# Pacing of the sync queue's first bulk loads in a ReLU and row-sum kernel in raw Bass

A Trainium2 kernel in raw Bass, reviewed for correctness before it was run.

## The reference

~~~python
import numpy as np
def setup_inputs():
    batch, seq, dim = 32, 512, 1024
    return {
        "x": np.random.randn(batch, seq, dim).astype(np.float32),
    }
def reference(x: np.ndarray) -> np.ndarray:
    relu_x = np.maximum(x, 0)
    return np.sum(relu_x, axis=-1).astype(np.float32)
import numpy as _np_drawn
_drawn = setup_inputs
def setup_inputs():
    _np_drawn.random.seed(29391719)
    return _drawn()
~~~

## The kernel before

This version passed the check below.

~~~python
import concourse.bass as bass
from concourse import mybir
P = 128
D = 1024
BIG = 16
NB = 3
REGIONS = [1, 111, 16]
CHUNKS = [[(0, 0, 1), (1, 0, 15)]] + [[(1, 16 * c + 15, 16)] for c in range(6)]
ACT_STEPS = [[16], [7, 9], [7, 9], [7, 9], [4, 5, 7], [3, 4, 5]]
DVE_STEPS = [[4, 5, 7], [7, 4, 5], [7, 4, 5], [7, 4, 5], [4, 5, 7], [3, 4, 5]]
TAIL = [8, 4, 2]
CUT = 912
HEAD = 256
def kernel_body(
    nc: bass.Bass,
    x: bass.AP,
    out: bass.AP,
):
    fp32 = mybir.dt.float32
    ALU = mybir.AluOpType
    AF = mybir.ActivationFunctionType
    X = mybir.AxisListType.X
    B, S, _ = x.shape
    J = B * S // P
    NBIG = len(CHUNKS)
    assert BIG * NBIG + sum(TAIL) + 2 == J == sum(REGIONS)
    xr = x.rearrange("b s d -> (b s) d")
    of = out.rearrange("b s -> (b s)")
    start = [sum(REGIONS[:i]) for i in range(len(REGIONS))]
    xv = [
        xr[P * s : P * (s + n), :].rearrange("(p j) d -> p j d", p=P)
        for s, n in zip(start, REGIONS)
    ]
    ov = [of[P * s : P * (s + n)].rearrange("(p j) -> p j", p=P) for s, n in zip(start, REGIONS)]
    buf = nc.alloc_sbuf_tensor("buf", [P, NB, BIG, D], fp32)
    w = D - CUT
    seam = nc.alloc_sbuf_tensor("seam", [P, 2 + w + HEAD + 2], fp32)
    res = nc.alloc_sbuf_tensor("res", [P, J], fp32)
    turned = nc.alloc_sbuf_tensor("turned", [P, 32], fp32)
    n_in = NBIG + len(TAIL) + 3
    s_in = [nc.alloc_semaphore(f"s_in{i}") for i in range(n_in)]
    s_act = nc.alloc_semaphore("s_act")
    s_dve = nc.alloc_semaphore("s_dve")
    s_fact = nc.alloc_semaphore("s_fact")
    s_fdve = nc.alloc_semaphore("s_fdve")
    s_half = nc.alloc_semaphore("s_half")
    s_seam = nc.alloc_semaphore("s_seam")
    s_last = nc.alloc_semaphore("s_last")
    s_turn = nc.alloc_semaphore("s_turn")
    s_store = nc.alloc_semaphore("s_store")
    s_out = nc.alloc_semaphore("s_out")
    sp, act, dve = nc.sync, nc.scalar, nc.vector
    NTWO = len(ACT_STEPS)
    done = [sum(map(len, DVE_STEPS[: c + 1])) for c in range(NTWO)]
    tb = NBIG % NB
    code = nc.main_func.blocks[0].instructions
    arrival = next(
        i
        for i, ins in enumerate(code)
        if ins.engine == mybir.EngineType.SP and type(ins).__name__ == "InstDrain"
    )
    for c in range(NBIG + 1):
        if c >= NB:
            sp.wait_ge(s_dve, done[c - NB])
        if c < NBIG:
            i = 0
            for g, j, n in CHUNKS[c]:
                sp.dma_start(
                    out=buf[:, c % NB, i : i + n, :], in_=xv[g][:, j : j + n, :]
                ).then_inc(s_in[c], 16)
                i += n
                if c == 0:
                    code.insert(arrival, code.pop())
                    arrival += 1
    r = 0
    tail = []
    for i, n in enumerate(TAIL):
        sp.dma_start(out=buf[:, tb, r : r + n, :], in_=xv[-1][:, r : r + n, :]).then_inc(
            s_in[NBIG + i], 16
        )
        tail.append((r, n, s_in[NBIG + i]))
        r += n
    rows = xv[-1].rearrange("p j d -> p (j d)")[:, r * D : (r + 2) * D]
    flat = buf[:, tb, r : r + 2, :].rearrange("p j d -> p (j d)")
    first, second, third = [(0, CUT), (D + D // 2, 2 * D), (D + HEAD, D + D // 2)]
    for k, (lo, hi) in enumerate((first, second, third)):
        sp.dma_start(out=flat[:, lo:hi], in_=rows[:, lo:hi]).then_inc(
            s_in[NBIG + len(TAIL) + k], 16
        )
    sp.dma_start(out=seam[:, 2 : 2 + w + HEAD], in_=rows[:, CUT : D + HEAD]).then_inc(s_seam, 16)
    sp.wait_ge(s_turn, 1)
    sp.dma_start(
        out=of[0:P].rearrange("(k q) -> k q", q=32), in_=turned[0:P:32, 0:32]
    ).then_inc(s_store, 16)
    sp.wait_ge(s_fact, 1)
    sp.wait_ge(s_fdve, 1)
    sp.wait_ge(s_in[-1], 16)
    sp.dma_start(out=ov[1][:, :], in_=res[:, start[1] : start[2]]).then_inc(s_store, 16)
    def on_act(t, acc):
        return act.activation(t, t, AF.Relu, accum_out=acc)
    def on_dve(t, acc):
        return dve.tensor_scalar(
            out=t, in0=t, scalar1=0.0, scalar2=None, op0=ALU.max, op1=ALU.add, accum_out=acc
        )
    def row(c, i):
        return buf[:, c % NB, i, :], res[:, c * BIG + i : c * BIG + i + 1]
    k = 0
    for c in range(NTWO):
        alone = BIG - sum(ACT_STEPS[c])
        act.wait_ge(s_in[c], 16 * len(CHUNKS[c]))
        r = 0
        ready = []
        for n in ACT_STEPS[c]:
            t = buf[:, c % NB, r : r + n, :]
            act.activation(t, t, AF.Relu).then_inc(s_act, 1)
            k += 1
            ready += [k] * n
            r += n
        for i in range(BIG - alone // 2, BIG):
            on_act(*row(c, i))
        if alone:
            dve.wait_ge(s_in[c], 16 * len(CHUNKS[c]))
            for i in range(BIG - alone, BIG - alone // 2):
                on_dve(*row(c, i))
        r = seen = 0
        for n in DVE_STEPS[c]:
            if ready[r + n - 1] > seen:
                seen = ready[r + n - 1]
                dve.wait_ge(s_act, seen)
            dve.tensor_reduce(
                out=res[:, c * BIG + r : c * BIG + r + n],
                in_=buf[:, c % NB, r : r + n, :],
                axis=X,
                op=ALU.add,
            ).then_inc(s_dve, 1)
            r += n
        if c == 1:
            dve.wait_ge(s_dve, done[c])
            dve.transpose(out=turned[:, :], in_=res[:, 0:32]).then_inc(s_turn, 1)
    j0 = NBIG * BIG
    for c in range(NTWO, NBIG):
        act.wait_ge(s_in[c], 16 * len(CHUNKS[c]))
        dve.wait_ge(s_in[c], 16 * len(CHUNKS[c]))
        for i in range(BIG):
            ins = (on_act if i % 2 else on_dve)(*row(c, i))
            if i >= BIG - 2:
                ins.then_inc(s_fact if i % 2 else s_fdve, 1)
    for r, n, s in tail:
        act.wait_ge(s, 16)
        dve.wait_ge(s, 16)
        for i in range(r, r + n):
            f = on_act if (i - r) % 2 else on_dve
            f(buf[:, tb, i, :], res[:, j0 + i : j0 + i + 1])
    lo, hi = first
    act.wait_ge(s_in[-3], 16)
    dve.wait_ge(s_in[-3], 16)
    on_act(flat[:, lo : CUT // 2], seam[:, 0:1]).then_inc(s_half, 1)
    on_dve(flat[:, CUT // 2 : hi], seam[:, 1:2]).then_inc(s_half, 1)
    k = 2 + w
    lo, hi = second
    act.wait_ge(s_in[-2], 16)
    on_act(flat[:, lo:hi], seam[:, k + HEAD : k + HEAD + 1]).then_inc(s_seam, 1)
    lo, hi = third
    dve.wait_ge(s_in[-1], 16)
    on_dve(flat[:, lo:hi], seam[:, k + HEAD + 1 : k + HEAD + 2]).then_inc(s_seam, 1)
    act.wait_ge(s_seam, 16 + 2)
    act.wait_ge(s_half, 2)
    on_act(seam[:, 0:k], res[:, J - 2 : J - 1]).then_inc(s_last, 1)
    dve.wait_ge(s_seam, 16 + 2)
    on_dve(seam[:, k : k + HEAD + 2], res[:, J - 1 : J]).then_inc(s_last, 1)
    sp.wait_ge(s_last, 2)
    sp.dma_start(out=ov[-1][:, :], in_=res[:, start[-1] : J]).then_inc(s_out, 16)
    sp.wait_ge(s_store, 16 * (len(REGIONS) - 1))
    sp.wait_ge(s_out, 16)
_INS = ['x']
_OUTS = [((32, 512), 'float32')]
def kernel(**inputs):
    import numpy as _np
    import concourse.bacc as _bacc
    from concourse import mybir as _mybir
    from concourse.bass_utils import run_bass_kernel_spmd as _run
    nc = _bacc.Bacc("TRN2", target_bir_lowering=False, num_devices=1)
    arrays, args = {}, []
    for name in _INS:
        a = _np.ascontiguousarray(inputs[name])
        if a.dtype.kind in "iu":
            a = a.astype(_np.int64)
        arrays[f"in_{name}_dram"] = a
        args.append(nc.dram_tensor(f"in_{name}_dram", a.shape, _mybir.dt.from_np(a.dtype), kind="ExternalInput").ap())
    for i, (shape, dtype) in enumerate(_OUTS):
        dt = _mybir.dt.from_np(_np.dtype(dtype))
        args.append(nc.dram_tensor(f"out_{i}_dram", shape, dt, kind="ExternalOutput").ap())
    kernel_body(nc, *args)
    r = _run(nc, [arrays], core_ids=[0])
    got = tuple(r.results[0][f"out_{i}_dram"] for i in range(len(_OUTS)))
    return got[0]
~~~

## The change

The kernel streams 16384 rows of 1024 floats through three SBUF slots, clips them at zero and sums each row, with ScalarE and VectorE sharing the work. The first chunk is loaded by two DMAs hoisted ahead of the start-up drain: one row per partition, then fifteen. The change makes the sync engine wait on the first chunk's semaphore before it issues the second chunk's load. The opening transfers then have the DMA engines to themselves, and the compute engines can start sooner.

~~~diff
--- before.py
+++ after.py
@@ -59,8 +59,10 @@
         for i, ins in enumerate(code)
         if ins.engine == mybir.EngineType.SP and type(ins).__name__ == "InstDrain"
     )
     for c in range(NBIG + 1):
+        if c == 1:
+            sp.wait_ge(s_in[0], 16)
         if c >= NB:
             sp.wait_ge(s_dve, done[c - NB])
         if c < NBIG:
             i = 0
~~~

## The check

The check is the build for the chip, then a run in the instruction-level simulator with its race detector on. The run must end, and the outputs must be finite and agree with the reference within bounds. The ways it can end:

A. it passes
B. a data race: two accesses to the same memory (SBUF, PSUM or DRAM) that nothing orders, a PSUM bank conflict among them
C. a semaphore race: a wait that different increments can meet, or an increment or clear that is not ordered with a wait and can change what the wait sees
D. deadlock or hang: instructions wait on each other for ever, whether the build finds the cycle, the simulator stops, or the run times out
E. NaN or inf turns up in an output or on the way
F. wrong values: finite, but they differ from the reference by more than the check allows
G. a read of memory that was never written or still holds another tile's data, or an access out of bounds
H. the build refuses the kernel: no space, an operand or instruction that the hardware rules do not allow, or a check of the builder such as low-precision accumulation
I. the chip stops the program with an error

## The review, before the run

**The new wait, counted.** The change adds `if c == 1: sp.wait_ge(s_in[0], 16)`. `CHUNKS[0]` is `[(0, 0, 1), (1, 0, 15)]`, so the loop body issues two DMAs at c = 0. Each carries `.then_inc(s_in[c], 16)`, so `s_in[0]` ends at 32. The consumers know this: `act.wait_ge(s_in[c], 16 * len(CHUNKS[c]))` asks for 32 at c = 0, and the VectorE wait does the same where that engine reads raw rows. The new wait asks for 16, half the total.

**What can meet 16.** The first DMA moves 128 × 4 KiB = 512 KiB and the second 7.5 MiB. Both leave the SP queue back to back, with no wait between them. Both have 128 partitions outermost, so each is spread over 16 DMA engines.

The Trainium skill's page "DMA: Bandwidth & Descriptors" says that completion is not FIFO per issuing engine. It also says that with two DMAs in flight on one semaphore, a threshold at the first one's count can be filled partly by the second. So 16 may mean the first DMA, the second, or a mixture. The author probably means "the small load has landed", but nothing enforces that. A race detector that asks which increments release a wait finds two unordered candidates.

**Do the other waits share this?** No.
- `s_half` waits for 2 of 2, `s_last` for 2 of 2, `s_seam` for 16 + 2 of 18, and `s_store` for 32 of 32. Each has unordered producers but waits for the whole sum.
- `s_act` and `s_dve` have intermediate thresholds, but each is raised by a single engine in program order.
- Every other `s_in[i]` has exactly one DMA.

The new line is the only partial wait on a semaphore with several DMAs in flight.

**Data consequences.** None are visible. After the wait SP loads chunks 1 and 2 into slots 1 and 2, which nothing has used. ScalarE and VectorE still wait for 32 before touching slot 0. Early release changes timing but not values, so a memory race or wrong numbers is unlikely.

**Deadlock.** Both DMAs on `s_in[0]` sit ahead of the wait in SP's stream, moved there by `code.insert(arrival, code.pop())`. That pop happens only at c = 0, directly after each DMA, so the new wait is not picked up by it. The count reaches 32 without help from another engine, and SP always proceeds.

**Slot reuse.** For c ≥ 3, `sp.wait_ge(s_dve, done[c - NB])` is unchanged. `done` is the running sum of `DVE_STEPS` lengths: 3, 6, 9, 12, 15, 18. Rows that ScalarE sums alone and the slot hand-overs are as in the version that passed.

**Shapes and space.** 112 + 14 + 2 = 128 = J, and the regions 1 + 111 + 16 agree. `buf` takes 192 KiB per partition, and `seam`, `res` and `turned` add about 2 KiB, within the usable 208 KiB. The change touches no operand.

**Uninitialised reads and numerics.** The seam's partial sums, the transpose of `res[:, 0:32]` and the stores are unchanged. Values still go through max with zero and an fp32 sum, so NaN has no new source.

**Least trusted place.** `sp.wait_ge(s_in[0], 16)`. It would be sound with 32, or with a semaphore of its own for the one-row load. The remaining doubt is whether the detector treats two DMAs of one queue as ordered, or ignores a wait on which no data depends. In either case the kernel would pass.

Chances: A 0.16, B 0.03, C 0.77, D 0.01, E 0.005, F 0.01, G 0.005, H 0.005, I 0.005.

Forecast: C.

## The result

The version failed with a semaphore race.

~~~text
SemaphoreRace: SP (I-52) waits for semaphore $100 s_in0 >= 16, which can be met by SP (I-49) (incremented it to 16) and also by SP (I-50) (incremented it to 32): on hardware the wait may pass after either.
~~~

## The repair

A later version passed the same check. Against the failing version:

~~~diff
--- before.py
+++ after.py
@@ -39,6 +39,7 @@
     turned = nc.alloc_sbuf_tensor("turned", [P, 32], fp32)
     n_in = NBIG + len(TAIL) + 3
     s_in = [nc.alloc_semaphore(f"s_in{i}") for i in range(n_in)]
+    s_row = nc.alloc_semaphore("s_row")
     s_act = nc.alloc_semaphore("s_act")
     s_dve = nc.alloc_semaphore("s_dve")
     s_fact = nc.alloc_semaphore("s_fact")
@@ -60,8 +61,6 @@
         if ins.engine == mybir.EngineType.SP and type(ins).__name__ == "InstDrain"
     )
     for c in range(NBIG + 1):
-        if c == 1:
-            sp.wait_ge(s_in[0], 16)
         if c >= NB:
             sp.wait_ge(s_dve, done[c - NB])
         if c < NBIG:
@@ -69,7 +68,7 @@
             for g, j, n in CHUNKS[c]:
                 sp.dma_start(
                     out=buf[:, c % NB, i : i + n, :], in_=xv[g][:, j : j + n, :]
-                ).then_inc(s_in[c], 16)
+                ).then_inc(s_in[c] if i or c else s_row, 16)
                 i += n
                 if c == 0:
                     code.insert(arrival, code.pop())
@@ -106,10 +105,11 @@
         )
     def row(c, i):
         return buf[:, c % NB, i, :], res[:, c * BIG + i : c * BIG + i + 1]
+    act.wait_ge(s_row, 16)
     k = 0
     for c in range(NTWO):
         alone = BIG - sum(ACT_STEPS[c])
-        act.wait_ge(s_in[c], 16 * len(CHUNKS[c]))
+        act.wait_ge(s_in[c], 16)
         r = 0
         ready = []
         for n in ACT_STEPS[c]:
@@ -121,7 +121,7 @@
         for i in range(BIG - alone // 2, BIG):
             on_act(*row(c, i))
         if alone:
-            dve.wait_ge(s_in[c], 16 * len(CHUNKS[c]))
+            dve.wait_ge(s_in[c], 16)
             for i in range(BIG - alone, BIG - alone // 2):
                 on_dve(*row(c, i))
         r = seen = 0
@@ -141,8 +141,8 @@
             dve.transpose(out=turned[:, :], in_=res[:, 0:32]).then_inc(s_turn, 1)
     j0 = NBIG * BIG
     for c in range(NTWO, NBIG):
-        act.wait_ge(s_in[c], 16 * len(CHUNKS[c]))
-        dve.wait_ge(s_in[c], 16 * len(CHUNKS[c]))
+        act.wait_ge(s_in[c], 16)
+        dve.wait_ge(s_in[c], 16)
         for i in range(BIG):
             ins = (on_act if i % 2 else on_dve)(*row(c, i))
             if i >= BIG - 2:
~~~

## Which parts matter

Each of these was run through the same check:

- only the part of the repair at lines 42 to 42 (from `s_act = nc.alloc_semaphore("s_act")`) of the failing version: failed with a semaphore race, as before
- only the part of the repair at lines 63 to 64 (from `if c == 1:`) of the failing version: passed the check
- only the part of the repair at lines 112 to 112 (from `act.wait_ge(s_in[c], 16 * len(CHUNKS[c]))`) of the failing version: read memory that it had not written, or went out of bounds ("RuntimeError: Attempt to read data for sbuf tensor buf (id: 6) accessed memory that's partially uninitialized")
- only the part of the repair at lines 124 to 145 (from `dve.wait_ge(s_in[c], 16 * len(CHUNKS[c]))`) of the failing version: failed with a semaphore race, as before

## Why

**The fault.** The change adds these lines to SP's load loop:

`if c == 1:`
`sp.wait_ge(s_in[0], 16)`

`CHUNKS[0]` is `[(0, 0, 1), (1, 0, 15)]`, so the pass at c = 0 issues two DMAs, and each carries `.then_inc(s_in[c], 16)`. Nothing else increments `s_in[0]`, so its total is 32, and SP never waits between the two DMAs. A threshold of 16 is half the total.

**The message.** `s_in0` has only these two increments, so I-49 and I-50 are the two loads of chunk 0, and I-52 carries the new wait. In the simulated run, I-49 brought the count to 16 and I-50 brought it to 32. The two completions are not ordered, so 16 does not say which load has landed. The report is about the meaning of the wait. No memory race was reported.

**What the repair does.** It deletes the two lines. It also gives the one-row load its own semaphore through `.then_inc(s_in[c] if i or c else s_row, 16)`, adds `act.wait_ge(s_row, 16)`, and turns every `16 * len(CHUNKS[c])` into 16.

**What the part runs decide.**
- Deleting the wait alone passed. The result is the version before the change. This is a cure: the ambiguous wait is gone, and no memory access depended on it. The price is the pacing. Chunk 1's load no longer waits for any part of chunk 0, and the repair does not restore that in another form.
- Allocating `s_row` alone failed as before, because nothing uses it.
- The part from line 124 to 145 alone failed as before. Those lines do not change any number. They serve chunks with `alone` above zero, which is only c = 5 (3 + 4 + 5 = 12 of 16 rows), and c = 6. Both chunks have one DMA, so `16 * len(CHUNKS[c])` was already 16.
- Changing only the ScalarE wait at line 112 failed with a read of partially uninitialized `buf`. At c = 0 that wait drops from 32 to 16 while both loads still increment `s_in[0]`. `ACT_STEPS[0]` is `[16]`, so the first activation reads all sixteen rows. With 16 counted, the one-row load may be all that has landed, and the other fifteen rows may still be on their way. This is the same half-count, now placed where data depends on it.

The semaphore split is therefore not needed for this check. It is consistent only as a set: ScalarE's two waits of 16, on `s_row` and `s_in[0]`, together ask for what the single wait of 32 asked for. The new `then_inc` line without the lower ScalarE threshold would leave `s_in[0]` at 16 against a wait for 32, which by the count never ends (not run).

**What is not settled.** Two ways to keep the pacing were not run: `sp.wait_ge(s_row, 16)` in place of the bad wait once the split is in, and `sp.wait_ge(s_in[0], 32)`. The second waits for the whole of chunk 0 and so is a different pacing. No run shows whether either gains time.

## On a chip

On a chip the harm would be to timing only: the Trainium skill's page "DMA: Bandwidth & Descriptors" says the engines of two DMAs in flight on one semaphore can fill the lower count together, so SP could issue chunk 1's load before the one-row load has fully landed. By the code no data would be wrong, since that load writes slot 1, not used before, and ScalarE still waits for 32 before it reads chunk 0. This was not run on a chip.

## The review in hindsight

The forecast was right. The deciding step was to count increments against the threshold: `s_in[0]` ends at 32 and the new wait asks for 16, with both loads issued back to back. Checking the other semaphores for a partial wait with several producers then isolated this line. The judgement that nothing depends on the early release fits the run in which deleting the wait alone passed.

Two details are loose. The review says the VectorE wait "does the same where that engine reads raw rows" and that "ScalarE and VectorE still wait for 32 before touching slot 0". At c = 0 `alone` is zero, so VectorE never waits on `s_in[0]`. It is ordered through `s_act`, which ScalarE raises after its own wait for 32.

The review also says that 16 may mean "the first DMA, the second, or a mixture". Both loads are spread over the same 16 engines from one queue, and a semaphore write lands only after that engine's earlier writes. On that basis the alternative to the first load is a mixture, with some engines counting twice, rather than the second load alone. Neither detail affects the letter.

The remedies it names, 32 or a separate semaphore, were not run as waits in SP. The repair drops that wait.

## What to carry to other kernels

When a wait is added on an existing semaphore, add up every increment that semaphore receives, and ask whether the threshold is the full total or a point that several unordered DMAs can reach. The increments of two DMAs from one queue on one semaphore, with no wait between them, are not ordered by their issue, so give a load that must be known to have landed its own semaphore, or wait for the whole sum. Check this even when the wait is only for pacing: the checker objects though no data depends on it, and the same half-count on a consumer's wait became a read of unwritten memory in the run of line 112 alone.
